# A change to a kernel

A Trainium2 kernel in Tile. Each change is traced through the code before it is run; then its result is given, and at the end why.

## The inputs

From the reference program:

~~~python
D_MODEL = 1024
BATCH = 1
SEQ = 512
DEPTH = 2
ATTN_WIDTH = D_MODEL // 2
HEAD_DIM = 64
N_ATTN_HEADS = ATTN_WIDTH // HEAD_DIM
CONV_WIDTH = D_MODEL - ATTN_WIDTH
CONV_K = 3
DILATED_BRANCHES = ((128, 1), (512, 4), (2048, 16))
BLOCK = 128
D_FF = 2816
N_SUB = 3
N_MOD = 3
IN_COLS = 3 * ATTN_WIDTH + 3 * CONV_WIDTH
EPS = 1e-6
NEG = -1e30
kernel_name = "hymba_dilated_attn_shortconv_macaron"
_drawn_inputs = setup_inputs
def setup_inputs(seed: int = 0) -> dict:
    key = jax.random.key(seed)
    ks = jax.random.split(key, 14)
    D = D_MODEL
    nrm = jax.random.normal
    return {
        "x": nrm(ks[0], (BATCH, SEQ, D), jnp.float32),
        "c": nrm(ks[1], (BATCH, D), jnp.float32),
        "w_ada": nrm(ks[2], (DEPTH, D, N_SUB * N_MOD * D), jnp.float32) * (0.5 * D ** -0.5),
        "b_ada": nrm(ks[3], (DEPTH, N_SUB * N_MOD * D), jnp.float32) * 0.02,
        "norm_g": 1.0 + 0.02 * nrm(ks[4], (DEPTH, N_SUB, D), jnp.float32),
        "w_in": nrm(ks[5], (DEPTH, D, IN_COLS), jnp.float32) * D ** -0.5,
        "q_norm_g": 1.0 + 0.02 * nrm(ks[6], (DEPTH, HEAD_DIM), jnp.float32),
        "k_norm_g": 1.0 + 0.02 * nrm(ks[7], (DEPTH, HEAD_DIM), jnp.float32),
        "conv_w": nrm(ks[8], (DEPTH, CONV_K, CONV_WIDTH), jnp.float32) * CONV_K ** -0.5,
        "conv_b": nrm(ks[9], (DEPTH, CONV_WIDTH), jnp.float32) * 0.02,
        "w_out": nrm(ks[10], (DEPTH, D, D), jnp.float32) * D ** -0.5,
        "ffn_w1": nrm(ks[11], (DEPTH, 2, D, 2 * D_FF), jnp.float32) * D ** -0.5,
        "ffn_w2": nrm(ks[12], (DEPTH, 2, D_FF, D), jnp.float32) * D_FF ** -0.5,
    }
def setup_inputs(seed=0):
    import zlib
    import numpy as np
    out = dict(_drawn_inputs(seed))
    spreads = {}
    factors = {'norm_g': 3.993, 'q_norm_g': 34.151, 'k_norm_g': 34.321, 'conv_b': 29.23}
    for name, (base, spread) in spreads.items():
        noise = np.random.default_rng([zlib.crc32(name.encode()), seed]).standard_normal(out[name].shape)
        drawn = base * np.exp(spread * noise) if base else spread * noise
        out[name] = __import__('jax').numpy.asarray(drawn.astype(out[name].dtype))
    for name, factor in factors.items():
        out[name] = (out[name] * factor).astype(out[name].dtype)
    return out
~~~

## The kernel

This version passes the check below. Parts that the changes do not touch are left out, as marked.

~~~python
import math
from contextlib import ExitStack, nullcontext
import numpy as np
import concourse.bass as bass
import concourse.tile as tile
from concourse import mybir
from concourse._compat import with_exitstack
F32 = mybir.dt.float32
F32R = mybir.dt.float32r
BF16 = mybir.dt.bfloat16
I32 = mybir.dt.int32
AF = mybir.ActivationFunctionType
ALU = mybir.AluOpType
AX = mybir.AxisListType
D = 1024
S = 512
DEPTH = 2
KD = D // 128
HEADS = 8
HD = 64
DFF = 2816
NF = DFF // 128
EPS = 1e-6
NEG = -1e30
NP = NF // 2
PARTS = ((0, 4), (4, 4), (8, 3))
MIXER = (("heads", 0), ("heads", 1), ("conv", 0), ("heads", 2), ("heads", 3), ("conv", 1), ("conv", 2), ("conv", 3))
SUMMED = 1536
ROOTED = 2560
DRAINED = 3328
PACE = 768
LATER = 2048
AHEAD = 2
LOADED = 2
MOVING = {2: 0, 1: 1, 3: 2, 5: 3, 7: 4, 6: 5, 4: 6}
SPLIT = 3
HALVES = (slice(0, 256), slice(256, 512))
def _units(t):
    for l in range(DEPTH):
        for s in range(3):
            if s == 1:
                for kind, n in MIXER:
                    if kind == "heads":
                        for u in range(4):
                            yield ("qkv", l, n, u), t["w_qkv"][l, n, u], 768
                    else:
                        for c in (2, 1, 0):
                            yield ("gcu", l, n, c), t["w_gcu"][l, n, c], D
                for j in range(KD):
                    yield ("out", l, j), t["w_out"][l, j], D
                continue
            which = s // 2
            for group in _ffn_order():
                for u in group:
                    if u[0] == "part":
                        p = u[1]
                        for j in range(KD):
                            src = t["w2a"][l, which, p, j] if p < 2 else t["w2b"][l, which, j]
                            yield ("w2", l, which, p, j), src, 2 * PARTS[p][1] * 128
                    else:
                        yield ("w1", l, which, *u), t["w1"][l, which, u[0]], D
def _ffn_order():
    order = [[(0, 1), (0, 2)], [(1, 1), (1, 2)], [(2, 1)], [(2, 2)]]
    order += [[u] for u in ((0, 5), (1, 5), (2, 5), (0, 6), (1, 6), (0, 7), (0, 4), (0, 3), (1, 7), (2, 6), (1, 4),
                            (1, 3))]
    ends = [p0 + n - 1 for p0, n in PARTS]
    for n in range(3, NP + 1):
        if n < NP:
            order += [[(n, p)] for p in (1, 2, 5)]
        order += [[(n - 1, 7)]]
        if n < NP:
            order += [[(n, 6)]]
        order += [[(n - 1, p)] for p in (4, 3)]
        if n - 1 in ends:
            order += [[("part", ends.index(n - 1))]]
    return order
@with_exitstack
def trunk(ctx: ExitStack, tc: tile.TileContext, t: dict):
    nc = tc.nc
    PSUM = bass.MemoryType.PSUM
    base = ctx.enter_context(tc.tile_pool(name="base", bufs=1))
    wp = ctx.enter_context(tc.tile_pool(name="wp", bufs=1))
    tmp = ctx.enter_context(tc.tile_pool(name="tmp", bufs=1))
    psum = ctx.enter_context(tc.tile_pool(name="psum", bufs=1, space=PSUM))
    def acc_bank():
        return psum.tile([128, 512], F32, name="acc", tag="acc", bufs=6)
    def tp_bank(dt=F32):
        return psum.tile([128, 512], dt, name="tp", tag="tp", bufs=2)
    s_bank = acc_bank
    def half_kb(name):
        return tmp.tile([128, S], F32, name=name, tag="ev", bufs=7)
    def sums():
        return tmp.tile([128, S], F32, name="ssq", tag="ssq", bufs=1)
    cb = base.tile([128, D], F32, name="cb")
    x = [base.tile([128, S], F32, name=f"x{j}") for j in range(KD)]
    par = base.tile([128, t["par"].shape[1]], F32, name="par")
    b_ada = par[:, 0:144].rearrange("p (l s m j) -> p l s m j", l=DEPTH, s=3, m=3)
# ... lines 98 to 100 left out
    ident = base.tile([128, 128], F32, name="ident")
    mask = base.tile([128, 512], F32, name="mask")
    identr = base.tile([128, 128], F32R, name="identr")
    ones = base.tile([128, 1], F32, name="ones")
    nc.vector.memset(ones, 1.0)
    row = base.tile([1, 128], F32, name="row")
    nc.vector.memset(row, 1.0)
    qkg = base.tile([128, DEPTH, 4, HD], F32, name="qkg")
    def late_constants():
        nc.sync.dma_start(mask, t["mask"])
        nc.sync.dma_start(qkg.rearrange("p l q h -> p (l q h)"), t["qkg"].to_broadcast([128, DEPTH * 4 * HD]))
        nc.vector.tensor_copy(identr, ident)
        for l in range(DEPTH):
            nc.vector.tensor_scalar(qkg[:, l, 0:2], qkg[:, l, 0:2], HD ** -0.5, None, op0=ALU.mult)
    def raw_tile():
        return wp.tile([128, 1024], F32, name="raw", tag="raw", bufs=6)
    def load(src, n=1024):
        raw = raw_tile()[:, :n]
        nc.sync.dma_start(raw, src)
        return raw
    def halves(key, raw, n=1024):
        pool, bufs = place.get(key, (wp, 4))
        hi = pool.tile([128, 1024], F32R, name="whi", tag="whi", bufs=bufs)[:, :n]
        lo = pool.tile([128, 1024], F32R, name="wlo", tag="wlo", bufs=bufs)[:, :n]
        nc.scalar.activation(hi, raw, AF.Copy)
        nc.vector.tensor_tensor(out=lo, in0=raw, in1=hi.bitcast(F32), op=ALU.subtract)
        return hi, lo
    order = list(_units(t))
    loaded, fetched = [], []
    blocks = {}
    sum_pool = []
    def negated(out, v):
        nc.scalar.activation(out, v, AF.Copy, scale=-1.0)
    def add_block(out, src):
        nc.gpsimd.dma_start(out, src, accum_op=ALU.add)
    def load_unit(key, src, n):
        if key[0] != "w1":
            return load(src, n)
        b11, b12, b21, b22 = (src[b] for b in range(4))
        pair, which = key[:4], key[4]
        if which == 1:
            a = sum_pool[0].tile([128, 1024], F32, name="sum", tag="sum", bufs=3)
            nc.sync.dma_start(a, b11)
            blocks[pair] = {"sum": a}
            return a
        if which in (2, 4):
            return load(b12 if which == 2 else b22)
        if which == 5:
            s = load(b21)
            add_block(s, b22)
            blocks[pair]["lower"] = s
            lower_added(pair)
            return s
        return None
    def lower_added(pair):
        b = blocks[pair]
        if "negated" in b and "lower" in b:
            add_block(b["sum"], b["lower"])
    def split_unit(key, raw, src, n):
        if key[0] != "w1":
            return halves(key, raw, n)
        pair, which = key[:4], key[4]
        b = blocks[pair]
        if which == 1:
            out = halves(key, raw)
            negated(raw, raw)
            b["negated"] = True
            lower_added(pair)
            return out
        if which == 6:
            a = b["sum"]
            out = halves(key, a)
            b["third"] = raw_tile()
            negated(b["third"], a)
            add_block(b["third"], src[3])
            negated(a, a)
            add_block(a, src[1])
            return out
        if which == 7:
            raw = b["third"]
        elif which == 3:
            raw = blocks.pop(pair)["sum"]
        return halves(key, raw)
    place = {}
    def fetch(upto):
        for i in range(len(loaded), min(upto + LOADED, len(order))):
            loaded.append(load_unit(*order[i]))
        for i in range(len(fetched), min(upto, len(order))):
            key, src, n = order[i]
            fetched.append(split_unit(key, loaded[i], src, n))
            loaded[i] = None
    used = [0]
    def weights(*key):
        i = used[0]
        used[0] += 1
        assert order[i][0] == key, (order[i][0], key)
        fetch(i + 1 + AHEAD)
        return fetched[i]
    steps = []
    def after(columns, step):
        steps.append([columns, step])
    def tick(columns):
        if steps:
            steps[0][0] -= columns
            while steps and steps[0][0] <= 0:
                over, step = steps.pop(0)
                step()
                if steps:
                    steps[0][0] += over
    def flush():
        while steps:
            steps.pop(0)[1]()
    def bulk(out, a, b, first, last):
        product(out, a, b, first, last)
        tick(out.shape[-1])
    def product(out, a, b, first, last):
        nc.tensor.matmul(out, a[0], b[0], start=first, stop=False)
        nc.tensor.matmul(out, a[0], b[1], start=False, stop=False)
        nc.tensor.matmul(out, a[1], b[0], start=False, stop=last)
    def shared_bulk(out, a, b, first):
        for i, (p, q) in enumerate(((a[0], b[0]), (a[0], b[1]), (a[1], b[0]))):
            nc.tensor.matmul(out, p, q, start=first and i == 0, stop=i == 2, skip_group_check=True)
        tick(out.shape[-1])
    mods = {}
    def mod_tile(l, s):
        raw = base.tile([128, 3, KD], F32, name=f"mod{l}{s}")
        fin = base.tile([128, 3, KD], F32, name=f"fin{l}{s}")
        mods[l, s] = raw, fin
        return raw, fin
    def ada_load(l, s, m, j):
        w = wp.tile([128, D], F32, name="ada", tag="ada", bufs=2)
        nc.sync.dma_start(w, t["w_ada"][l, (s * 3 + m) * KD + j])
        return w
    def ada_job(w, l, s, m, j):
        raw, _ = mods[l, s]
        nc.vector.scalar_tensor_tensor(w, w, 1.0, cb, op0=ALU.mult, op1=ALU.mult,
                                       accum_out=raw[:, m, j:j + 1])
    def ada_norm(l, s, j, raw=None):
        fin = mods[l, s][1]
        raw = mods[l, s][0][:, 0:2, j] if raw is None else raw
        nc.vector.tensor_tensor(out=fin[:, 0:2, j], in0=raw, in1=b_ada[:, l, s, 0:2, j], op=ALU.add)
        nc.vector.scalar_tensor_tensor(fin[:, 1, j], fin[:, 1, j], 1.0, norm_g[:, l, s, j],
                                       op0=ALU.add, op1=ALU.mult)
    def ada_gate(l, s):
        raw, fin = mods[l, s]
        nc.vector.tensor_tensor(out=fin[:, 2], in0=raw[:, 2], in1=b_ada[:, l, s, 2], op=ALU.add)
        if s != 1:
            nc.vector.tensor_scalar(fin[:, 2], fin[:, 2], 0.5, None, op0=ALU.mult)
    jobs = []
    ended = []
    ready = []
    def next_job(n=1):
        for _ in range(n):
            if jobs:
                fetch_job(2)
                f, args = jobs.pop(0)
                w = ready.pop(0)
                with tc.issue_after(ended[0].ins) if ended else nullcontext():
                    f(*w, *args)
    def fetch_job(n):
        for f, args in jobs[len(ready):n]:
            ready.append([ada_load(*args)] if f is ada_job else [])
    def later(l, s):
        def gate(l, s):
            for j in range(KD):
                jobs.append((ada_job, (l, s, 2, j)))
            jobs.append((ada_gate, (l, s)))
        def norm(l, s):
            mod_tile(l, s)
            for j in range(KD):
                for m in range(2):
                    jobs.append((ada_job, (l, s, m, j)))
            jobs.append((ada_norm, (l, s, slice(0, KD))))
# ... lines 274 to 283 left out
    def rsqrt(ss, n, inv):
        def small(dt=F32):
            return tmp.tile([128, 8], dt, name="sm", tag="sm", bufs=24)[:, :n]
        def product(p, q):
            o = small()
            nc.vector.tensor_tensor(out=o, in0=p, in1=q, op=ALU.mult)
            return o
        def line(p, k, c, dt=F32):
            o = small(dt)
            nc.vector.tensor_scalar(o, p, k, c, op0=ALU.mult, op1=ALU.add)
            return o
        def joined(p, c, q, op):
            o = small()
            nc.vector.scalar_tensor_tensor(o, p, c, q, op0=op, op1=ALU.mult)
            return o
        a = line(ss, inv, EPS)
        y = line(a.bitcast(I32), -0.5, float(0x5F1FFFF9), I32).bitcast(F32)
        k = 0.703952253
        y = joined(joined(product(y, y), -k, a, ALU.mult), k * 2.38924456, y, ALU.add)
        e = product(product(y, y), a)
        return joined(product(line(e, 0.375, -1.25), e), 1.875, y, ALU.add)
    def square(j, cols):
        sq = half_kb("sq")[:, :cols.stop - cols.start]
        nc.scalar.activation(sq, x[j][:, cols], AF.Square)
        return sq
    def squares(acc, j, cols):
        if j == 0:
            nc.scalar.activation(acc[:, cols], x[j][:, cols], AF.Square)
        else:
            nc.vector.tensor_tensor(out=acc[:, cols], in0=acc[:, cols], in1=square(j, cols), op=ALU.add)
    def inv_rms(parts, n):
        ss = tp_bank()
        for k, v in enumerate(parts):
            for i in range(n):
                nc.tensor.matmul(ss[:, i:i + 1], v[:, i * 128:(i + 1) * 128], ones, start=k == i == 0,
                                 stop=k == len(parts) - 1 and i == n - 1, skip_group_check=True)
        return rsqrt(ss[:, 0:n], n, 1.0 / D)
    def spread(r, rb=None):
        n = r.shape[-1]
        rb = tp_bank() if rb is None else rb
        for i in range(n):
            nc.tensor.transpose(rb[:, i * 128:(i + 1) * 128], r[:, i:i + 1].to_broadcast([128, 128]), ident)
        return rb[:, :n * 128]
    def new_h():
        two = [base.tile([128, 14 * S], F32R, name="h", tag="h", bufs=2) for _ in range(2)]
        return [two[k // 2][:, k % 2 * 7 * S:(k % 2 + 1) * 7 * S] for k in range(KD // 2)] + two
    def plain(h):
        hh = [h[k // 2][:, k % 2 * 1024:k % 2 * 1024 + 512] for k in range(KD)]
        hl = [h[k // 2][:, k % 2 * 1024 + 512:k % 2 * 1024 + 1024] for k in range(KD)]
        return hh, hl
    def moving(h, k, which):
        o = MOVING[which] * 512
        return h[k][:, o:o + 256], h[k][:, o + 256:o + 512]
    def scaled(z, l, s, rb, cols, j):
        nc.vector.scalar_tensor_tensor(z, x[j][:, cols], mods[l, s][1][:, 1, j:j + 1], rb, op0=ALU.mult, op1=ALU.mult)
    def shifted(hi, lo, l, s, z, j):
        shift = mods[l, s][1][:, 0, j:j + 1]
        nc.scalar.activation(hi, z, AF.Identity, bias=shift)
        nc.vector.scalar_tensor_tensor(lo, z, shift, hi.bitcast(F32), op0=ALU.add, op1=ALU.subtract)
    def modulate(h, l, s, rb, cols, j):
        hh, hl = plain(h)
        z = half_kb("z")[:, :cols.stop - cols.start]
        scaled(z, l, s, rb, cols, j)
        shifted(hh[j][:, cols], hl[j][:, cols], l, s, z, j)
    class Blocks:
        def __init__(self, l, s, h, pool, first):
            self.l, self.s, self.h, self.pool = l, s, h, pool
            self.first = [v.rearrange("p (k i n) -> p k i n", k=2, i=2) for v in first]
            self.late = {}
            self.made = set()
        def shift(self, out, z, j):
            nc.scalar.activation(out, z, AF.Identity, bias=mods[self.l, self.s][1][:, 0, j:j + 1])
        def early(self, rb, k):
            z = half_kb("z").rearrange("p (i n) -> p i n", i=2)
            v = self.first[k // 2][:, k % 2]
            for i, j in enumerate((2 * k + 1, 2 * k)):
                scaled(z[:, i], self.l, self.s, rb, HALVES[0], j)
                self.shift(v[:, i], z[:, i], j)
            to = self.h[k][:, 0:1024].rearrange("p (c i n) -> p c i n", c=2, i=2)
            split(to[:, :, 0], to[:, :, 1], v)
        def put(self, two, which, v):
            o = MOVING[which] * 512
            to = self.h[KD // 2 + two].rearrange("p (k c) -> p k c", k=2)[:, :, o:o + 512]
            split(to[:, :, 0:256], to[:, :, 256:512], v)
        def combine(self, out, a, b):
            nc.vector.tensor_tensor(out=out, in0=a, in1=b, op=ALU.subtract)
        def t1(self, rb, two):
            b12, b22 = [self.pool.tile([128, S], F32, name="tv", tag="tv", bufs=4)
                        .rearrange("p (k n) -> p k n", k=2) for _ in range(2)]
            t = half_kb("t").rearrange("p (k n) -> p k n", k=2)
            for i, v in enumerate((b12, b22)):
                for k in range(2):
                    j = 4 * two + 2 * k + i
                    scaled(v[:, k], self.l, self.s, rb, HALVES[1], j)
                    self.shift(v[:, k], v[:, k], j)
                if i == 0:
                    self.combine(t, b12, self.first[two][:, :, 1])
            self.put(two, 5, t)
            self.late[two] = b12, b22, t
            self.made.add((5, two))
        def t2(self, two):
            b12, b22, t = self.late[two]
            self.combine(t, b22, t)
            self.put(two, 6, t)
            self.made.add((6, two))
        def t3(self, two):
            b12, b22, t = self.late[two]
            self.combine(b12, b22, b12)
            self.put(two, 7, b12)
            self.made.add((7, two))
        def t4(self, two):
            b12, b22, t = self.late[two]
            self.combine(t, self.first[two][:, :, 0], t)
            self.put(two, 4, t)
            self.put(two, 3, b22)
            self.made.add((4, two))
            self.made.add((3, two))
    def split(hi, lo, v):
        nc.scalar.activation(hi, v, AF.Copy)
        return nc.vector.tensor_tensor(out=lo, in0=v, in1=hi.bitcast(F32), op=ALU.subtract)
    class Tail:
        blocks = []
        def __init__(self, l, s):
            self.l, self.s = l, s
            self.nl, self.ns = (l, s + 1) if s < 2 else (l + 1, 0)
            self.last = self.nl == DEPTH
            if not self.last:
                self.acc = sums()
                self.parts = {}
        def add(self, j, ps, cols, done):
            gate = mods[self.l, self.s][1][:, 2, j:j + 1]
            nc.vector.scalar_tensor_tensor(x[j][:, cols], ps, gate, x[j][:, cols], op0=ALU.mult, op1=ALU.add)
            if done and self.last:
                nc.sync.dma_start(t["out"][j][:, cols], x[j][:, cols])
            elif done and j < KD - SPLIT:
                squares(self.acc, j, cols)
            elif done:
                self.parts.setdefault(cols.start, [self.acc[:, cols]]).append(square(j, cols))
        def run(self, ks, key, done, pool=None, side_by_side=0):
            ws = {}
            n = len(ks)
            def products(ps, j, cols, which):
                for i in which:
                    a = [w[:, i * 128:(i + 1) * 128] for w in ws[j]]
                    bulk(ps, a, [v[:, cols] for v in ks[i]], i == 0, i == n - 1)
            def part(j, cols):
                ps = acc_bank()[:, :cols.stop - cols.start]
                products(ps, j, cols, range(n))
                self.add(j, ps, cols, done)
            full = KD - SPLIT if done else KD
            j0 = 0
            if side_by_side:
                banks = [acc_bank() for _ in range(2)]
                for j in range(2):
                    ws[j] = weights(*key, j)
                    products(banks[j], j, slice(0, S), range(n - side_by_side))
                for j in range(2):
                    products(banks[j], j, slice(0, S), range(n - side_by_side, n))
                    self.add(j, banks[j], slice(0, S), done)
                next_job(4)
                j0 = 2
            for j in range(j0, full):
                ws[j] = weights(*key, j)
                part(j, slice(0, S))
                next_job(2)
            if full == KD:
                return None
            for j in range(full, KD):
                ws[j] = weights(*key, j)
            fetch(used[0] + 4 - SPLIT)
            h = blocks = None
            if not self.last:
                h = new_h()
                blocks = Blocks(self.nl, self.ns, h, *pool()) if self.ns != 1 else None
            def norm(cols):
                r = []
                after(SUMMED, lambda: r.append(inv_rms(self.parts[cols.start], 2)))
                after(ROOTED, lambda: r.append(spread(r[0])))
                return r
            def change(half, rb):
                for j in range(KD):
                    modulate(h, self.nl, self.ns, rb, HALVES[half], j)
            r = None
            for cols in HALVES:
                for j in range(full, KD):
                    part(j, cols)
# ... lines 470 to 489 left out
    def evacuation(l, which, hid_pool):
        banks, sums_of = {}, {}
        hid = {}
        def silu(v):
            nc.scalar.activation(v, v, AF.Silu)
        def added(n, i, bank):
            v = sums_of[n, i]
            nc.vector.tensor_tensor(out=v, in0=bank, in1=v, op=ALU.add)
            return v
        def copied(n, i):
            sums_of[n, i] = half_kb("ev")
            nc.scalar.activation(sums_of[n, i], banks[n, "a"], AF.Copy)
        def hidden(n, half, gate, up):
            if n not in hid:
                hp = hid_pool[0]
                hid[n] = [hp.tile([128, 2, S], F32R, name=m, tag=m, bufs=PARTS[0][1]) for m in ("hidh", "hidl")]
            v = half_kb("hid")
            nc.vector.tensor_tensor(out=v, in0=up, in1=gate, op=ALU.mult)
            a, b = [z[:, :, HALVES[half]] for z in hid[n]]
            ended[:] = [split(a, b, v.rearrange("p (f n) -> p f n", f=2))]
        def done(n, p):
            if p == 1:
                copied(n, 1)
            elif p == 2:
                silu(added(n, 1, banks.pop((n, "b"))))
            elif p == 6:
                copied(n, 2)
            elif p == 7:
                copied(n, 3)
                added(n, 3, banks[n, "c"])
            elif p == 4:
                hidden(n, 0, sums_of.pop((n, 1)), banks.pop((n, "a")))
            elif p == 3:
                gate = added(n, 2, banks.pop((n, "c")))
                silu(gate)
                hidden(n, 1, gate, sums_of.pop((n, 3)))
                sums_of.pop((n, 2))
        return banks, done, hid
    BANKS = {1: "a", 6: "a", 7: "a", 4: "a", 2: "b", 5: "c", 3: "c"}
    class Feed:
        def __init__(self, l, which, h, group, banks):
            self.h, self.group, self.banks = h, group, banks
            self.opened = set()
            self.ws = []
            for n, p in group:
                self.ws.append(weights("w1", l, which, n, p))
                if p in (1, 2, 5):
                    banks[n, BANKS[p]] = acc_bank()
                    self.opened.add((n, p))
        def step(self, k):
            for (n, p), w in zip(self.group, self.ws):
                while p > 2 and (p, k // 2) not in Tail.blocks[0].made:
                    steps.pop(0)[1]()
                for f in range(2):
                    o = (f * 4 + k) * 128
                    shared_bulk(self.banks[n, BANKS[p]][:, f * 256:f * 256 + 256], [v[:, o:o + 128] for v in w],
                                moving(self.h, k, p), (n, p) in self.opened and k == f == 0)
    def feed(l, which, h, group, banks, done):
        f = Feed(l, which, h, group, banks)
        for k in range(KD // 2):
            f.step(k)
        for n, p in group:
            done(n, p)
    def ffn(l, s, h, carried, groups=()):
        which = s // 2
# ... lines 555 to 557 left out
        banks, done, hid = evacuation(l, which, pool)
        todo = _ffn_order()
        if groups:
            todo = todo[groups[1]:]
            groups[0](banks, done)
        while todo[0][0] != (0, 4):
            feed(l, which, h, todo.pop(0), banks, done)
        flush()
        carried.close()
        stack = ExitStack()
        pool.append(stack.enter_context(tc.tile_pool(name="hid", bufs=1)))
        for group in todo:
            if group[0][0] != "part":
                feed(l, which, h, group, banks, done)
                if s == l == 0 and group[0][0] < PARTS[0][1]:
                    next_job(group[0][1] in (7, 4, 3))
                else:
                    next_job(group[0][1] == 3)
                continue
            p = group[0][1]
            p0, np = PARTS[p]
            ks = [[z[:, f] for z in hid[n]] for n in range(p0, p0 + np) for f in range(2)]
            def room():
                hp = pool[0]
                return (stack.enter_context(tc.tile_pool(name="next", bufs=1)),
                        [hp.tile([128, D], F32, name="hva", tag=m, bufs=PARTS[0][1]) for m in ("hidh", "hidl")])
            out = tail.run(ks, ("w2", l, which, p), p == len(PARTS) - 1, room, 2 if p == len(PARTS) - 1 else 0)
        next_job(len(jobs))
        return out, stack
    def mixer(l, s, h):
        hh, hl = plain(h)
        spare = [z[:, 4 * S:] for z in h[:KD // 2]]
        turns = {"v": 0, "abb": 0}
        def spare_part(name, n):
            i = turns[name]
            turns[name] = (i + 1) % (12 if name == "v" else 6)
            per = 3 * S // n
            return spare[i // per + (0 if name == "v" else 2)][:, i % per * n:i % per * n + n]
        tail = Tail(l, s)
        with tc.tile_pool(name="mix", bufs=1) as mp:
            y = {}
            def project(g):
                ws = [weights("qkv", l, g, u) for u in range(4)]
                qk, v = [], []
                for pair in ((0, 1), (2, 3)):
# ... lines 603 to 611 left out
                    ss = tmp.tile([128, 8], F32, name="sm", tag="sm", bufs=24)
                    raw = []
                    for i, ps in enumerate(banks):
                        sq = mp.tile([128, 256], F32, name="qq", tag="qq", bufs=2)
# ... lines 616 to 620 left out
                        qn = mp.tile([128, 256], F32, name="qn", tag="qn", bufs=3).rearrange("p (a h) -> p a h", h=HD)
# ... lines 622 to 625 left out
                    for i, qn in enumerate(raw):
                        nc.vector.tensor_tensor(out=qn, in0=qn, op=ALU.mult,
                                                in1=r[:, 4 * i:4 * i + 4, None].to_broadcast([128, 4, HD]))
                        qt = mp.tile([128, 6, 2, HD], F32R, name="qk", tag="qk", bufs=4)
# ... lines 630 to 633 left out
            def attend(g, qk, v):
                y[g] = mp.tile([128, S], F32, name="ya", tag="y", bufs=8)
                stacks = [[None] * 3 for _ in range(2)]
                probs, moved = {}, {}
                def lift(i, n):
                    stacks[i][n] = stack(qk, i + 2 * n)
                def soften(b, i):
                    probs[b, i] = softmax(b, stacks[i])
                def turn(b, i):
                    half = b // 2
                    if b % 2 == 0:
                        moved[half, i] = [mp.tile([128, 4, 256], F32R, name=n, tag=n, bufs=2) for n in ("ph", "pl")]
# ... lines 646 to 653 left out
                def weigh(half, i):
                    ps = s_bank()[:, :256]
                    n = 2 * half + 2
                    for c in range(n):
                        for m, z in enumerate(moved[half, i]):
                            nc.tensor.matmul(ps, v[c][:, i], z[:, c], start=c == m == 0, stop=c == n - 1 and m == 1)
                    rows, others = slice(64 * i, 64 * i + 64), slice(64 - 64 * i, 128 - 64 * i)
                    out = y[g][rows, HALVES[half]]
                    nc.scalar.activation(out, ps[others], AF.Copy)
                    nc.vector.tensor_tensor(out=out, in0=ps[rows], in1=out, op=ALU.add)
# ... lines 664 to 671 left out
            def stack(qk, c):
                ps = tp_bank(F32R)
                for b in range(4):
                    nc.tensor.transpose(ps[:, b * 128:(b + 1) * 128], qk[b][:, c], identr)
                st = spare_part("abb", S)
                nc.scalar.activation(st, ps.bitcast(F32), AF.Copy)
                return st
            def softmax(b, stacks):
# ... lines 680 to 686 left out
                m = tmp.tile([128, 8], F32, name="sm", tag="sm", bufs=24)
# ... lines 688 to 693 left out
            def conv(j):
# ... lines 695 to 702 left out
                cu = mp.tile([128, S + 2], F32, name="cu", tag="cu", bufs=1)
# ... lines 704 to 706 left out
                yt = mp.tile([128, S], F32, name="yc", tag="y", bufs=8)
# ... lines 708 to 726 left out
        op = stack.enter_context(tc.tile_pool(name="out", bufs=1))
# ... lines 728 to 730 left out
    def first_tiles(pool):
        return [pool.tile([128, D], F32, name="hva", tag="hva", bufs=2) for _ in range(2)]
    def open_sums():
        sum_stack.append(ExitStack())
        sum_pool[:] = [sum_stack[0].enter_context(tc.tile_pool(name="sum", bufs=1))]
# ... lines 736 to 739 left out
    sp = stack.enter_context(tc.tile_pool(name="start", bufs=1))
    ada = []
    def load_ada():
        ada.append(sp.tile([128, 2, KD, 128], F32, name="ada", tag="ada", bufs=3))
        nc.sync.dma_start(ada[-1].rearrange("p i k n -> p (i k n)"), t["w_ada0"][len(ada) - 1])
    c = [half_kb("c")[0:1] for _ in range(2)]
    for half in range(2):
        nc.sync.dma_start(c[half], t["c"][:, half * 512:half * 512 + 512])
    cs = sp.tile([128, KD], F32, name="cs")
    nc.sync.dma_start(cs, t["cT"])
    for j in range(KD):
        nc.sync.dma_start(x[j], t["xT"][j])
        if j == 3:
            nc.sync.dma_start(ident, t["ident"])
            nc.sync.dma_start(par, t["par"])
    load_ada()
    load_ada()
    fetch(2)
    load_ada()
    nc.scalar.activation(cs, cs, AF.Silu)
    for half in range(2):
        ps = acc_bank()
        cols = slice(half * 512, half * 512 + 512)
        nc.tensor.matmul(ps, row, c[half], start=True, stop=True)
        nc.scalar.activation(cb[:, cols], ps, AF.Silu)
    rb = spread(inv_rms([square(j, slice(0, S)) for j in range(KD)], 4), acc_bank())
    h = new_h()
    first = Blocks(0, 0, h, sp, first_tiles(sp))
    Tail.blocks[:] = [first]
    mod_banks = {}
    def ada_products(k, m):
        if m == 0:
            mod_banks[k] = tp_bank()
        for i in range(2):
            for kt in range(KD):
                nc.tensor.matmul(mod_banks[k][:, 2 * m + i:2 * m + i + 1], ada[2 * k + m][:, i, kt], cs[:, kt:kt + 1],
                                 start=m == i == kt == 0, stop=kt == KD - 1, skip_group_check=True)
        if 2 * k + m + 3 < KD:
            load_ada()
    def side_by_side(banks, done):
        groups = _ffn_order()[:2]
        f = None
        ada_products(0, 0)
        for k in range(KD // 2):
            ada_products(k, 1)
            ada_norm(0, 0, slice(2 * k, 2 * k + 2), mod_banks.pop(k)[:, 0:4].rearrange("p (m i) -> p m i", m=2))
            first.early(rb[:, 0:256], k)
            if k == 0:
                f = Feed(0, 0, h, groups[0] + groups[1], banks)
            if k + 1 < KD // 2:
                ada_products(k + 1, 0)
            f.step(k)
            if k % 2:
                first.t1(rb[:, 256:512], k // 2)
        for n, p in groups[0] + groups[1]:
            done(n, p)
        late_constants()
        for step in (first.t2, first.t3, first.t4):
            for two in range(2):
                after(LATER // 2, lambda step=step, two=two: step(two))
    groups = (side_by_side, 2)
    for l in range(DEPTH):
        for s in range(3):
# ... lines 803 to 811 left out
def _mask():
    p = np.arange(128)[:, None]
    s = np.arange(512)[None, :]
    dist = 384 + p - s
    n = np.zeros((128, 512), np.int64)
    for window, dilation in ((128, 1), (512, 4), (2048, 16)):
        n += (dist >= 0) & (dist <= window) & (dist % dilation == 0)
    return np.where(n > 0, np.log(np.maximum(n, 1)), NEG).astype(np.float32)
def _laid_out(inp):
    c = np.ascontiguousarray
    a = {k: np.asarray(v) for k, v in inp.items()}
    out = {}
    out["c"] = c(a["c"].reshape(1, D))
    out["xT"] = c(a["x"][0].T.reshape(KD, 128, S))
    out["w_ada"] = c(a["w_ada"].transpose(0, 2, 1).reshape(DEPTH, 72, 128, D))
    out["cT"] = c(a["c"].reshape(KD, 128).T)
    w = a["w_ada"][0][:, :2 * D].reshape(KD, 128, 2, KD // 2, 2, 128)
    out["w_ada0"] = c(w.transpose(3, 2, 1, 4, 0, 5).reshape(KD, 128, 2 * D))
    out["par"] = c(np.concatenate([
        a["b_ada"].reshape(DEPTH * 72, 128).T,
        a["norm_g"].reshape(DEPTH * 3 * KD, 128).T,
        a["conv_w"].reshape(DEPTH, 3, 4, 128).transpose(3, 0, 2, 1).reshape(128, 24),
        a["conv_b"].reshape(DEPTH * 4, 128).T], axis=1))
    out["ident"] = np.eye(128, dtype=np.float32)
    out["mask"] = _mask()
    q, k = a["q_norm_g"], a["k_norm_g"]
    out["qkg"] = c(np.stack([q, q, k, k], axis=1).reshape(1, DEPTH * 4 * HD))
    w = a["w_in"]
    qkv = w[:, :, :1536].reshape(DEPTH, 4, 2, 128, 3, 4, 128)
    out["w_qkv"] = c(qkv.transpose(0, 5, 1, 3, 2, 4, 6).reshape(DEPTH, 4, 4, 128, 768))
    gcu = w[:, :, 1536:].reshape(DEPTH, KD, 128, 3, 4, 128)
    out["w_gcu"] = c(gcu.transpose(0, 4, 3, 2, 1, 5).reshape(DEPTH, 4, 3, 128, D))
    wo = a["w_out"].reshape(DEPTH, KD, 128, KD, 128)
    wo = np.concatenate([wo[:, 4:], wo[:, :4]], axis=1)
    out["w_out"] = c(wo.transpose(0, 3, 2, 1, 4).reshape(DEPTH, KD, 128, D))
    w1 = a["ffn_w1"].reshape(DEPTH, 2, KD // 2, 2, 128, 2, NP, 2, 128)
    out["w1"] = c(w1.transpose(0, 1, 6, 5, 3, 4, 7, 2, 8).reshape(DEPTH, 2, NP, 4, 128, D))
    w2 = a["ffn_w2"].reshape(DEPTH, 2, NF, 128, KD, 128)
    wa = w2[:, :, :16].reshape(DEPTH, 2, 2, 8, 128, KD, 128)
    out["w2a"] = c(wa.transpose(0, 1, 2, 5, 4, 3, 6).reshape(DEPTH, 2, 2, KD, 128, D))
    out["w2b"] = c(w2[:, :, 16:].transpose(0, 1, 4, 3, 2, 5).reshape(DEPTH, 2, KD, 128, 768))
    return out
def kernel(**inputs):
    import concourse.bacc as bacc
    from concourse.bass_utils import run_bass_kernel_spmd as run
    nc = bacc.Bacc("TRN2", target_bir_lowering=False, num_devices=1, dynamic_dma_scratch_size=4096)
    arrays, aps = {}, {}
    for name, a in _laid_out(inputs).items():
        arrays[f"in_{name}"] = a
        aps[name] = nc.dram_tensor(f"in_{name}", a.shape, F32, kind="ExternalInput").ap()
    aps["out"] = nc.dram_tensor("out_0", (KD, 128, S), F32, kind="ExternalOutput").ap()
    with tile.TileContext(nc) as tc:
        trunk(tc, aps)
    r = run(nc, [arrays], core_ids=[0])
    out = r.results[0]["out_0"]
    return np.ascontiguousarray(out.reshape(D, S).T)[None]
~~~

## The check

Each version is built for the chip and then run in the instruction-level simulator with its race detector on. The run must end, and the outputs must be finite and agree with the reference within bounds. A version can fail by a data race, a semaphore race, a deadlock, NaN or inf, wrong values, a read of memory that it has not written, or a refusal by the build. The simulator fills memory that was never written with NaN and refuses most reads of bytes that still belong to an earlier tile. Tile gives a tile its slot at its first write; tiles of one tag take their slots in the order in which the code first writes them, while other ready work may be reordered; a deadlock over slots is found when the kernel is built. The race detector takes semaphore waits and drains, with what follows from them, as order. Queue order serves between TensorE's matmuls and transposes, except in the row-tile case below; on another engine it does not order a compute instruction's write after an earlier compute instruction's read, whatever the distance. It also counts as data races, when nothing orders them, two engines on one PSUM bank and 32-partition quadrant, reads included; two matmuls from different row tiles of one tiling mode into one bank and quadrant; and two Pool instructions in which different Q7 cores both read or both write the same 16 partitions, the cores being counted from each operand's start partition. A wait on an engine's compute instruction covers its earlier compute instructions. Most reads of SBUF or PSUM bytes last written under another tensor's name are refused, padding included.

## Change 1, to the kernel above

~~~diff
--- before.py
+++ after.py
@@ -32,6 +32,7 @@
 LATER = 2048
 AHEAD = 2
 LOADED = 2
+SUMS = 2
 MOVING = {2: 0, 1: 1, 3: 2, 5: 3, 7: 4, 6: 5, 4: 6}
 SPLIT = 3
 HALVES = (slice(0, 256), slice(256, 512))
@@ -61,19 +62,19 @@
                         yield ("w1", l, which, *u), t["w1"][l, which, u[0]], D
 def _ffn_order():
     order = [[(0, 1), (0, 2)], [(1, 1), (1, 2)], [(2, 1)], [(2, 2)]]
-    order += [[u] for u in ((0, 5), (1, 5), (2, 5), (0, 6), (1, 6), (0, 7), (0, 4), (0, 3), (1, 7), (2, 6), (1, 4),
-                            (1, 3))]
+    order += [[u] for u in ((0, 5), (1, 5), (0, 6), (1, 6), (0, 7), (2, 5), (0, 4), (0, 3), (1, 7), (2, 6), (1, 4),
+                            (1, 3), (3, 1), (2, 7), (3, 2), (2, 4), (2, 3))]
     ends = [p0 + n - 1 for p0, n in PARTS]
-    for n in range(3, NP + 1):
-        if n < NP:
-            order += [[(n, p)] for p in (1, 2, 5)]
-        order += [[(n - 1, 7)]]
-        if n < NP:
-            order += [[(n, 6)]]
-        order += [[(n - 1, p)] for p in (4, 3)]
+    for n in range(3, NP):
+        order += [[(n, 5)], [(n, 6)]]
         if n - 1 in ends:
             order += [[("part", ends.index(n - 1))]]
-    return order
+        for p, q in ((1, 7), (2, 4)):
+            if n + 1 < NP:
+                order += [[(n + 1, p)]]
+            order += [[(n, q)]]
+        order += [[(n, 3)]]
+    return order + [[("part", len(PARTS) - 1)]]
 @with_exitstack
 def trunk(ctx: ExitStack, tc: tile.TileContext, t: dict):
     nc = tc.nc
@@ -113,7 +114,7 @@
         for l in range(DEPTH):
             nc.vector.tensor_scalar(qkg[:, l, 0:2], qkg[:, l, 0:2], HD ** -0.5, None, op0=ALU.mult)
     def raw_tile():
-        return wp.tile([128, 1024], F32, name="raw", tag="raw", bufs=6)
+        return wp.tile([128, 1024], F32, name="raw", tag="raw", bufs=5)
     def load(src, n=1024):
         raw = raw_tile()[:, :n]
         nc.sync.dma_start(raw, src)
@@ -126,11 +127,9 @@
         nc.vector.tensor_tensor(out=lo, in0=raw, in1=hi.bitcast(F32), op=ALU.subtract)
         return hi, lo
     order = list(_units(t))
-    loaded, fetched = [], []
+    loaded, fetched = {}, []
     blocks = {}
     sum_pool = []
-    def negated(out, v):
-        nc.scalar.activation(out, v, AF.Copy, scale=-1.0)
     def add_block(out, src):
         nc.gpsimd.dma_start(out, src, accum_op=ALU.add)
     def load_unit(key, src, n):
@@ -138,53 +137,47 @@
             return load(src, n)
         b11, b12, b21, b22 = (src[b] for b in range(4))
         pair, which = key[:4], key[4]
+        b = blocks.setdefault(pair, {})
         if which == 1:
-            a = sum_pool[0].tile([128, 1024], F32, name="sum", tag="sum", bufs=3)
-            nc.sync.dma_start(a, b11)
-            blocks[pair] = {"sum": a}
-            return a
-        if which in (2, 4):
-            return load(b12 if which == 2 else b22)
+            b[11] = sum_pool[0].tile([128, 1024], F32, name="left", tag="left", bufs=3)
+            nc.sync.dma_start(b[11], b11)
+            return b[11]
         if which == 5:
-            s = load(b21)
-            add_block(s, b22)
-            blocks[pair]["lower"] = s
-            lower_added(pair)
-            return s
-        return None
-    def lower_added(pair):
-        b = blocks[pair]
-        if "negated" in b and "lower" in b:
-            add_block(b["sum"], b["lower"])
+            b["sum"] = sum_pool[0].tile([128, 1024], F32, name="sum", tag="sum", bufs=2)
+            nc.sync.dma_start(b["sum"], b21)
+            add_block(b["sum"], b22)
+            return b["sum"]
+        if which == 2:
+            b[12] = load(b12)
+            return b[12]
+        return load(b22) if which == 4 else None
     def split_unit(key, raw, src, n):
         if key[0] != "w1":
             return halves(key, raw, n)
         pair, which = key[:4], key[4]
         b = blocks[pair]
+        if which == 6:
+            raw = b.pop("sum")
+        elif which == 7:
+            raw = b.pop(11)
+        elif which == 3:
+            raw = blocks.pop(pair)[12]
+        out = halves(key, raw)
         if which == 1:
-            out = halves(key, raw)
-            negated(raw, raw)
-            b["negated"] = True
-            lower_added(pair)
-            return out
-        if which == 6:
-            a = b["sum"]
-            out = halves(key, a)
-            b["third"] = raw_tile()
-            negated(b["third"], a)
-            add_block(b["third"], src[3])
-            negated(a, a)
-            add_block(a, src[1])
-            return out
-        if which == 7:
-            raw = b["third"]
-        elif which == 3:
-            raw = blocks.pop(pair)["sum"]
-        return halves(key, raw)
+            nc.scalar.activation(raw, raw, AF.Copy, scale=-1.0)
+        elif which == 5:
+            nc.vector.tensor_tensor(out=raw, in0=raw, in1=b[11], op=ALU.add)
+            add_block(b[11], src[2])
+        elif which == 6:
+            nc.vector.tensor_tensor(out=b[12], in0=b[12], in1=raw, op=ALU.subtract)
+        return out
     place = {}
+    lead = [AHEAD, LOADED, SUMS]
     def fetch(upto):
-        for i in range(len(loaded), min(upto + LOADED, len(order))):
-            loaded.append(load_unit(*order[i]))
+        for i in range(min(upto + lead[1] + lead[2], len(order))):
+            key, src, n = order[i]
+            if i not in loaded and (i < upto + lead[1] or key[0] == "w1" and key[4] == 5):
+                loaded[i] = load_unit(key, src, n)
         for i in range(len(fetched), min(upto, len(order))):
             key, src, n = order[i]
             fetched.append(split_unit(key, loaded[i], src, n))
@@ -194,7 +187,7 @@
         i = used[0]
         used[0] += 1
         assert order[i][0] == key, (order[i][0], key)
-        fetch(i + 1 + AHEAD)
+        fetch(i + 1 + lead[0])
         return fetched[i]
     steps = []
     def after(columns, step):
@@ -235,10 +228,9 @@
         raw, _ = mods[l, s]
         nc.vector.scalar_tensor_tensor(w, w, 1.0, cb, op0=ALU.mult, op1=ALU.mult,
                                        accum_out=raw[:, m, j:j + 1])
-    def ada_norm(l, s, j, raw=None):
-        fin = mods[l, s][1]
-        raw = mods[l, s][0][:, 0:2, j] if raw is None else raw
-        nc.vector.tensor_tensor(out=fin[:, 0:2, j], in0=raw, in1=b_ada[:, l, s, 0:2, j], op=ALU.add)
+    def ada_norm(l, s, j):
+        raw, fin = mods[l, s]
+        nc.vector.tensor_tensor(out=fin[:, 0:2, j], in0=raw[:, 0:2, j], in1=b_ada[:, l, s, 0:2, j], op=ALU.add)
         nc.vector.scalar_tensor_tensor(fin[:, 1, j], fin[:, 1, j], 1.0, norm_g[:, l, s, j],
                                        op0=ALU.add, op1=ALU.mult)
     def ada_gate(l, s):
@@ -302,21 +294,18 @@
         y = joined(joined(product(y, y), -k, a, ALU.mult), k * 2.38924456, y, ALU.add)
         e = product(product(y, y), a)
         return joined(product(line(e, 0.375, -1.25), e), 1.875, y, ALU.add)
-    def square(j, cols):
-        sq = half_kb("sq")[:, :cols.stop - cols.start]
-        nc.scalar.activation(sq, x[j][:, cols], AF.Square)
-        return sq
     def squares(acc, j, cols):
         if j == 0:
             nc.scalar.activation(acc[:, cols], x[j][:, cols], AF.Square)
-        else:
-            nc.vector.tensor_tensor(out=acc[:, cols], in0=acc[:, cols], in1=square(j, cols), op=ALU.add)
-    def inv_rms(parts, n):
+            return
+        sq = half_kb("sq")[:, :cols.stop - cols.start]
+        nc.scalar.activation(sq, x[j][:, cols], AF.Square)
+        nc.vector.tensor_tensor(out=acc[:, cols], in0=acc[:, cols], in1=sq, op=ALU.add)
+    def inv_rms(acc, n):
         ss = tp_bank()
-        for k, v in enumerate(parts):
-            for i in range(n):
-                nc.tensor.matmul(ss[:, i:i + 1], v[:, i * 128:(i + 1) * 128], ones, start=k == i == 0,
-                                 stop=k == len(parts) - 1 and i == n - 1, skip_group_check=True)
+        for i in range(n):
+            nc.tensor.matmul(ss[:, i:i + 1], acc[:, i * 128:(i + 1) * 128], ones, start=(i == 0), stop=(i == n - 1),
+                             skip_group_check=True)
         return rsqrt(ss[:, 0:n], n, 1.0 / D)
     def spread(r, rb=None):
         n = r.shape[-1]
@@ -388,7 +377,7 @@
             self.made.add((6, two))
         def t3(self, two):
             b12, b22, t = self.late[two]
-            self.combine(b12, b22, b12)
+            self.combine(b12, b12, b22)
             self.put(two, 7, b12)
             self.made.add((7, two))
         def t4(self, two):
@@ -409,16 +398,13 @@
             self.last = self.nl == DEPTH
             if not self.last:
                 self.acc = sums()
-                self.parts = {}
         def add(self, j, ps, cols, done):
             gate = mods[self.l, self.s][1][:, 2, j:j + 1]
             nc.vector.scalar_tensor_tensor(x[j][:, cols], ps, gate, x[j][:, cols], op0=ALU.mult, op1=ALU.add)
             if done and self.last:
                 nc.sync.dma_start(t["out"][j][:, cols], x[j][:, cols])
-            elif done and j < KD - SPLIT:
+            elif done:
                 squares(self.acc, j, cols)
-            elif done:
-                self.parts.setdefault(cols.start, [self.acc[:, cols]]).append(square(j, cols))
         def run(self, ks, key, done, pool=None, side_by_side=0):
             ws = {}
             n = len(ks)
@@ -440,12 +426,12 @@
                 for j in range(2):
                     products(banks[j], j, slice(0, S), range(n - side_by_side, n))
                     self.add(j, banks[j], slice(0, S), done)
-                next_job(4)
                 j0 = 2
             for j in range(j0, full):
                 ws[j] = weights(*key, j)
                 part(j, slice(0, S))
-                next_job(2)
+                if not done:
+                    next_job(2)
             if full == KD:
                 return None
             for j in range(full, KD):
@@ -457,7 +443,7 @@
                 blocks = Blocks(self.nl, self.ns, h, *pool()) if self.ns != 1 else None
             def norm(cols):
                 r = []
-                after(SUMMED, lambda: r.append(inv_rms(self.parts[cols.start], 2)))
+                after(SUMMED, lambda: r.append(inv_rms(self.acc[:, cols], 2)))
                 after(ROOTED, lambda: r.append(spread(r[0])))
                 return r
             def change(half, rb):
@@ -566,13 +552,13 @@
         carried.close()
         stack = ExitStack()
         pool.append(stack.enter_context(tc.tile_pool(name="hid", bufs=1)))
-        for group in todo:
+        for at, group in enumerate(todo):
             if group[0][0] != "part":
                 feed(l, which, h, group, banks, done)
-                if s == l == 0 and group[0][0] < PARTS[0][1]:
-                    next_job(group[0][1] in (7, 4, 3))
-                else:
-                    next_job(group[0][1] == 3)
+                if group[0][1] in (7, 3):
+                    left = len(jobs) - 2 * KD * sum(g[0][0] == "part" and g[0][1] < len(PARTS) - 1 for g in todo[at:])
+                    places = sum(g[0][1] in (7, 3) for g in todo[at:])
+                    next_job(max(0, -(-left // places)))
                 continue
             p = group[0][1]
             p0, np = PARTS[p]
@@ -582,7 +568,7 @@
                 return (stack.enter_context(tc.tile_pool(name="next", bufs=1)),
                         [hp.tile([128, D], F32, name="hva", tag=m, bufs=PARTS[0][1]) for m in ("hidh", "hidl")])
             out = tail.run(ks, ("w2", l, which, p), p == len(PARTS) - 1, room, 2 if p == len(PARTS) - 1 else 0)
-        next_job(len(jobs))
+        assert not jobs, len(jobs)
         return out, stack
     def mixer(l, s, h):
         hh, hl = plain(h)
@@ -740,13 +726,11 @@
     sp = stack.enter_context(tc.tile_pool(name="start", bufs=1))
     ada = []
     def load_ada():
-        ada.append(sp.tile([128, 2, KD, 128], F32, name="ada", tag="ada", bufs=3))
-        nc.sync.dma_start(ada[-1].rearrange("p i k n -> p (i k n)"), t["w_ada0"][len(ada) - 1])
+        ada.append(sp.tile([128, 2, D], F32, name="ada", tag="ada", bufs=3))
+        nc.sync.dma_start(ada[-1], t["w_ada"][0, 0:2 * KD].rearrange("(m j) p n -> j p m n", m=2)[len(ada) - 1])
     c = [half_kb("c")[0:1] for _ in range(2)]
     for half in range(2):
         nc.sync.dma_start(c[half], t["c"][:, half * 512:half * 512 + 512])
-    cs = sp.tile([128, KD], F32, name="cs")
-    nc.sync.dma_start(cs, t["cT"])
     for j in range(KD):
         nc.sync.dma_start(x[j], t["xT"][j])
         if j == 3:
@@ -754,43 +738,41 @@
             nc.sync.dma_start(par, t["par"])
     load_ada()
     load_ada()
+    lead[:] = 0, 0, 0
     fetch(2)
-    load_ada()
-    nc.scalar.activation(cs, cs, AF.Silu)
     for half in range(2):
         ps = acc_bank()
         cols = slice(half * 512, half * 512 + 512)
         nc.tensor.matmul(ps, row, c[half], start=True, stop=True)
         nc.scalar.activation(cb[:, cols], ps, AF.Silu)
-    rb = spread(inv_rms([square(j, slice(0, S)) for j in range(KD)], 4), acc_bank())
+    acc = sums()
+    for j in range(KD):
+        squares(acc, j, slice(0, S))
+    load_ada()
+    rb = spread(inv_rms(acc, 4), acc_bank())
     h = new_h()
     first = Blocks(0, 0, h, sp, first_tiles(sp))
     Tail.blocks[:] = [first]
-    mod_banks = {}
-    def ada_products(k, m):
-        if m == 0:
-            mod_banks[k] = tp_bank()
-        for i in range(2):
-            for kt in range(KD):
-                nc.tensor.matmul(mod_banks[k][:, 2 * m + i:2 * m + i + 1], ada[2 * k + m][:, i, kt], cs[:, kt:kt + 1],
-                                 start=m == i == kt == 0, stop=kt == KD - 1, skip_group_check=True)
-        if 2 * k + m + 3 < KD:
-            load_ada()
     def side_by_side(banks, done):
         groups = _ffn_order()[:2]
-        f = None
-        ada_products(0, 0)
+        feeds = []
         for k in range(KD // 2):
-            ada_products(k, 1)
-            ada_norm(0, 0, slice(2 * k, 2 * k + 2), mod_banks.pop(k)[:, 0:4].rearrange("p (m i) -> p m i", m=2))
+            for j in (2 * k, 2 * k + 1):
+                for m in range(2):
+                    ada_job(ada[j][:, m], 0, 0, m, j)
+                if len(ada) < KD:
+                    load_ada()
+            ada_norm(0, 0, slice(2 * k, 2 * k + 2))
             first.early(rb[:, 0:256], k)
-            if k == 0:
-                f = Feed(0, 0, h, groups[0] + groups[1], banks)
-            if k + 1 < KD // 2:
-                ada_products(k + 1, 0)
-            f.step(k)
-            if k % 2:
-                first.t1(rb[:, 256:512], k // 2)
+            if k < 2:
+                feeds.append(Feed(0, 0, h, groups[k], banks))
+            for f in feeds:
+                for i in range(k) if f is feeds[-1] and k == 1 else ():
+                    f.step(i)
+                f.step(k)
+            if k > 1:
+                first.t1(rb[:, 256:512], k - 2)
+        lead[:] = AHEAD, LOADED, SUMS
         for n, p in groups[0] + groups[1]:
             done(n, p)
         late_constants()
@@ -824,9 +806,6 @@
     out["c"] = c(a["c"].reshape(1, D))
     out["xT"] = c(a["x"][0].T.reshape(KD, 128, S))
     out["w_ada"] = c(a["w_ada"].transpose(0, 2, 1).reshape(DEPTH, 72, 128, D))
-    out["cT"] = c(a["c"].reshape(KD, 128).T)
-    w = a["w_ada"][0][:, :2 * D].reshape(KD, 128, 2, KD // 2, 2, 128)
-    out["w_ada0"] = c(w.transpose(3, 2, 1, 4, 0, 5).reshape(KD, 128, 2 * D))
     out["par"] = c(np.concatenate([
         a["b_ada"].reshape(DEPTH * 72, 128).T,
         a["norm_g"].reshape(DEPTH * 3 * KD, 128).T,
@@ -854,7 +833,7 @@
 def kernel(**inputs):
     import concourse.bacc as bacc
     from concourse.bass_utils import run_bass_kernel_spmd as run
-    nc = bacc.Bacc("TRN2", target_bir_lowering=False, num_devices=1, dynamic_dma_scratch_size=4096)
+    nc = bacc.Bacc("TRN2", target_bir_lowering=False, num_devices=1, dynamic_dma_scratch_size=2048)
     arrays, aps = {}, {}
     for name, a in _laid_out(inputs).items():
         arrays[f"in_{name}"] = a
~~~

### Trace

1. The diff in order.
   - `_ffn_order`: units interleave differently.
   - `raw`: 6 buffers to 5.
   - `loaded` becomes a dict.
   - Weight sums: tag `left` (3) and tag `sum` (2). b21+b22 is loaded early, up to `SUMS` units ahead.
   - `fetch`: takes its distances from `lead`.
   - `ada_norm`, `squares`, `inv_rms`: one accumulator `ssq` replaces the list of squares.
   - `t3`: sign flipped.
   - Jobs: a quota after products 7 and 3, and an assert at the end.
   - Start: `ada` tiles go through DVE jobs instead of PE columns, and two `Feed`s replace one.
   - Inputs `cT` and `w_ada0` are dropped; DMA scratch goes from 4096 to 2048.

2. Algebra of the seven products. Split 1 makes `left` = -A11. At 5, `raw = sum + b[11]` gives A21+A22-A11 = S2, and `add_block(b[11], src[2])` gives A21-A11. At 6 the halves of S2 are taken, then `b[12] - raw` gives A12-S2. At 7 the weight is A21-A11, the negative of the old A22-S2 = A11-A21. `combine(b12, b12, b22)` is B12-B22, the negative of the old B22-B12. The two signs cancel. Product 3 uses A12-S2 with b22, as before. `t4` reads `t`, `first` and `b22` only, so the changed `b12` has no later reader.

3. Is every product present and in a legal order? Positions: 0–5 are products 1 and 2 of n=0,1,2; then (0,5) 6, (1,5) 7, (0,6) 8, (1,6) 9, (0,7) 10, (2,5) 11, (0,4) 12, (0,3) 13, (1,7) 14, (2,6) 15, (1,4), (1,3), (3,1) 18, (2,7), (3,2), (2,4), (2,3) 22. For n=3: 5, 6, (4,1), 7, (4,2), 4, 3. For n=10: 5, 6, 7, 4, 3, then part 2. Each n keeps 1, 2, 5, 6, 7, 4, 3, which `done` needs for banks a, b and c. Part 0 follows (4,6), after (3,3); part 1 follows (8,6), after (7,3). `_units` uses the same function, so the assert in `weights` holds.

4. PSUM `acc`, six banks. At position 11 a0, a1, a2, c0, c1, c2 are live: six. (0,4) and (0,3) open none and pop a0 and c0. In the steady state a(n), c(n) and a(n+1) are live, then b(n+1) briefly. At the start `rb` plus four product banks make five.

5. Could the weight slots deadlock? `sum`: sum0 and sum1 live; (2,5) is loaded in code at `fetch(8)`, before split (0,6) at position 8 is traced. Its DMA waits for sum0, whose last readers are the halves and the `b[12]` subtraction of (0,6). Neither needs sum2, so the wait resolves. `left`: b11 of n=3 (position 18) waits for split (0,7), position 10. `raw`: b12 of 0, 1, 2 are held until 13, 17 and 22; (0,4) and (1,4) take slots four and five; (3,2) at 20 needs a slot freed at 12 or 13. Later at most three `raw` tiles outlast a request, as b12(4) and two w2 tiles do in part 0, so five suffice.

6. `fetch` bookkeeping. `i not in loaded` stays false after `loaded[i] = None`, so nothing loads twice. Everything below `upto` is loaded, since `upto <= upto + lead[1]`. (n,1) precedes (n,5), so `b[11]` exists and is negated when split 5 reads it. With `lead` zero, `fetch(2)` handles (0,1) and (0,2); the second `Feed` fetches units 2 and 3. Four live pairs of `whi`/`wlo` fit four buffers.

7. `ev`, seven slots. With three n in flight: three copies of product 1, (0,2), (1,2), (0,3) make six; `hid` is the seventh. The two `t` tiles of `t1` also sit there. In the first ffn six steps at 1024 columns total 6144, which (2,1), (2,2), (0,5) supply at 2048 each, so `t4` precedes (0,6). For other ffns the registration is left out; even if `t4` came later it needs no slot that (0,3) holds, so the copy only waits.

8. Start. `w_ada[0, 0:16]` as `(m j) p n -> j p m n` picks row m*8+j, matching `ada_load` at s=0, and shape [128,2,1024] fits the tile. `ada_job` writes `raw[:, m, j]` for m=0,1 and both j of the pair before `ada_norm` reads them. `cb` is fully written by two Silu halves. Three `ada` slots: the fourth load follows the jobs on `ada[0]`. The second feed at k=1 runs step 0, then step 1; both run k=2 and 3, so each bank gets four steps and one start. `t1(0)` at k=2 and `t1(1)` at k=3 come after `early` of the k they read. `mod_tile(0, 0)` lies in unseen lines, but the old `ada_norm` used the same entry.

9. `ssq`. `squares` writes all of `acc` at j=0 before adding. `inv_rms(self.acc[:, cols], 2)` indexes 256 columns. The call of `norm` is left out; its lambda previously read a list filled by the same `add`. One buffer is enough: the start's accumulator is finished at `inv_rms`, long before a tail's first square.

10. Job quota: is the (0,0) gate ready before part 0? `later` is partly left out. The second loop starts at (0,4), so places are (0,3), then 7 and 3 of n=1..10: 21, seven before part 0. Gate (0,0) needs nine jobs. If ffn (0,0) carries gates and norms through s=2, that is 9+26+26 = 61: left = 61-32 = 29, ceil(29/21) = 2, and it stays 2 for all seven places: 14 jobs, enough. The old places total 61 as well (12+7+32+10), which supports that count. With 52 jobs the gate would be late, but no printed line says so.

11. Does the assert hold? At (10,3) places = 1 and no unfinished part remains below the last, so everything left is run. Only a job queued inside the final run could break it; none is printed. `ended` is empty before the first `hidden`, and the loop's first place, (0,3), follows (0,4).

12. Space, in bytes. base: 4096+16384+896+512+2048+512+32+512+2048+1152+57344 = 85536. wp: 20480+32768+8192 = 61440. tmp: 14336+2048+768 = 17152. sum pool: 20480. Total 184608. Start pool 24576+8192+8192 = 40960, or hid 32768 plus next 8192, also 40960: 225568. If the scratch constant is bytes per partition, about 227,200 can be used, leaving about 1,600. With the old scratch of 4096 it would not fit, so that reduction pays for the growth. The Trainium skill's SBUF page gives 224 KiB active less a descriptor scratch; it does not say how small that scratch may be. The pools `mix` and `out` are not summed.

13. Engine rules. The accumulating DMAs are issued from gpsimd, which the Trainium skill's DMA page requires. That page also warns that an accumulate loses other writes landing in between: `add_block(b[11], ...)` follows the negation and the DVE read, and split 7 reads afterwards, each a dependency on one named tile that Tile turns into a wait. The new DVE operands are fp32 SBUF from partition 0.

14. Weighing. No certain fault is found. The riskiest new access is the accumulate into `left` between the S2 add and the split of product 7, closed by Tile's tracking of that tile. Remaining risks are the margin of about 1,600 bytes, the smaller scratch and the job count in unseen lines. The forecast is a pass.

Verdict before the run: it passes the check (chance of passing: 75 in 100).

### Result

The version passed the check. It also gave the right result on a Trainium2 chip.

## Why change 1 passed

A near version deadlocked:

~~~text
DeadlockException: Deadlock detected!
Tile ada_785 (needed by I-786, InstDMACopy from kernel.py::225) is waiting for a slot of tag 'ada' (without tag= or offset=, a tile's tag is its name) of pool 'wp' (bufs=2); all of that tag's slots are held by ada_780, ada_782.
Tile hid_742 (needed by I-743, InstTensorTensor from kernel.py::493) is waiting for a slot of tag 'ev' of pool 'tmp' (bufs=7); all of that tag's slots are held by ev_397, ev_401, ev_466, ev_610, ev_640, ev_670, ev_703.
[cut]
~~~

From that version to this one:

~~~diff
--- before.py
+++ after.py
@@ -63,6 +63,6 @@
 def _ffn_order():
     order = [[(0, 1), (0, 2)], [(1, 1), (1, 2)], [(2, 1)], [(2, 2)]]
-    order += [[u] for u in ((0, 5), (1, 5), (0, 6), (1, 6), (0, 7), (1, 7), (0, 4), (0, 3), (2, 5), (1, 4), (1, 3),
-                            (2, 6), (3, 1), (2, 7), (3, 2), (2, 4), (2, 3))]
+    order += [[u] for u in ((0, 5), (1, 5), (0, 6), (1, 6), (0, 7), (2, 5), (0, 4), (0, 3), (1, 7), (2, 6), (1, 4),
+                            (1, 3), (3, 1), (2, 7), (3, 2), (2, 4), (2, 3))]
     ends = [p0 + n - 1 for p0, n in PARTS]
     for n in range(3, NP):
~~~

The tightest place is tag `ev`, `bufs=7`. In `done`, products 1, 6 and 7 each take a tile through `copied`. These are returned only after the matching `hidden`, and `hidden` itself takes one more tile (`v = half_kb("hid")`).

In the passing order `(0, 6), (1, 6), (0, 7), (2, 5), (0, 4)`, the copies alive at (0,4) are three from product 1, two from product 6 and one from product 7: six. `hid` takes the seventh slot. Product 5 copies nothing; it only opens a PSUM bank, the sixth of six. (0,4) and (0,3) then return the three copies of n=0 before (1,7) copies.

The near version ran `(0, 7), (1, 7), (0, 4)`. Now seven copies precede the first `hidden`, and none can be returned until it runs. The message shows this: `hid_742` waits for `ev`, and all seven holders are named ev. That it is (0,4) is likely, from the count; the message names no product. The `ada_785` line is likely a consequence, since `next_job` places its jobs behind `ended`, the last `hidden` split.

The rule, a slot comes at first write in code order and a cycle over slots is refused at build, comes from what the section on the check states of Tile and from the message.

The trace in hindsight. The forecast was right. Step 7 decided it: its six live copies plus `hid` are exactly the limit that the near version exceeded, and its 6144 columns correctly return the `t` tiles before (0,6). The step did not say that moving (1,7) earlier would break it.

One count proves false: in step 10 the old places total 60 (11+7+32+10), not 61, because the old order has (0,7) before (0,4), so it is fed in the `while` loop, which calls no `next_job`. The support that step 10 drew from that match falls away; the verdict did not hang on it. 

Steps 7, 8, 9, 10 and 11 rested partly on left-out lines; the 61 jobs of step 10 are a guess that the result does not confirm as a number. The pass settles that the jobs run out, that the smaller scratch is accepted and that the pools fit; it does not confirm the margin of about 1,600 bytes. The chip run supports the right result there for the inputs tried.

To carry over. When units of interleaved work are reordered, count for each tag the tiles still held when the first tile-returning step asks for its own slot; here six copies plus one fit seven `ev` slots, and seven copies deadlock.
